# A change to a kernel

A Trainium2 kernel in raw Bass. Each change is traced through the code before it is run; then its result is given, and at the end why.

## The inputs

From the reference program:

~~~python
D_MODEL = 1024
BATCH = 1
SEQ = 256
DEPTH = 2
GRID_W = 64
CTX_LEN = 256
EPS = 1e-6
GLA_HEADS = 4
GLA_DV = D_MODEL // 2 // GLA_HEADS
GLA_DK = GLA_DV // 2
GLA_RANK = 16
GLA_NORMALIZER = 16.0
GLA_CHUNK = 64
CONV_CH = D_MODEL // 2
CONV_WIDTH = 31
ATT_HEAD_DIM = 128
ATT_HEADS = D_MODEL // ATT_HEAD_DIM
ATT_KV_HEADS = max(1, ATT_HEADS // 4)
ATT_BLOCK = 128
ROPE_THETA = 10000.0
MOE_GROUPS = 4
MOE_EXPERTS_PER_GROUP = 4
MOE_EXPERTS = MOE_GROUPS * MOE_EXPERTS_PER_GROUP
MOE_TOP_K = 2
MOE_HIDDEN = D_MODEL // 2
N_EVEN = (DEPTH + 1) // 2
N_ODD = DEPTH // 2
EVEN_SPLITS = [GLA_HEADS * GLA_DK, GLA_HEADS * GLA_DK, GLA_HEADS * GLA_DV, GLA_HEADS * GLA_DV,
               GLA_RANK, GLA_RANK, CONV_CH, CONV_CH]
EVEN_IN = int(sum(EVEN_SPLITS))
EVEN_MIX = GLA_HEADS * GLA_DV + CONV_CH
ODD_IN = (ATT_HEADS + 2 * ATT_KV_HEADS) * ATT_HEAD_DIM
ODD_MIX = ATT_HEADS * ATT_HEAD_DIM
kernel_name = "hybrid_gla_conv_gqa_hmoe_dit"
~~~

The reference program's inputs, by name, type and shape:

~~~text
x: float32 [1, 256, 1024]
c: float32 [1, 1024]
ctx: float32 [1, 256, 1024]
c_ctx: float32 [1024]
ada_w: float32 [2, 1024, 6144]
ada_b: float32 [2, 6144]
even_w_in: float32 [1, 1024, 2592]
even_dec_w_f: float32 [1, 16, 256]
even_dec_b_f: float32 [1, 256]
even_dec_w_b: float32 [1, 16, 256]
even_dec_b_b: float32 [1, 256]
even_gla_norm_g: float32 [1, 128]
even_conv_w: float32 [1, 31, 1, 512]
even_conv_b: float32 [1, 512]
even_conv_norm_g: float32 [1, 512]
even_conv_norm_b: float32 [1, 512]
even_w_out: float32 [1, 1024, 1024]
odd_w_in: float32 [1, 1024, 1536]
odd_q_norm_g: float32 [1, 128]
odd_k_norm_g: float32 [1, 128]
odd_w_out: float32 [1, 1024, 1024]
moe_w_group: float32 [2, 1024, 4]
moe_b_group: float32 [2, 4]
moe_w_router: float32 [2, 1024, 4, 4]
moe_b_router: float32 [2, 4, 4]
moe_w_gate: float32 [2, 16, 1024, 512]
moe_w_up: float32 [2, 16, 1024, 512]
moe_w_down: float32 [2, 16, 512, 1024]
final_norm_g: float32 [1024]
~~~

## The kernel

This version passes the check below. Parts that the changes do not touch are left out, as marked.

~~~python
from contextlib import ExitStack
import numpy as np
import concourse.bass as bass
from concourse import mybir
ALU = mybir.AluOpType
ACT = mybir.ActivationFunctionType
F32 = mybir.dt.float32
I32 = mybir.dt.int32
U32 = mybir.dt.uint32
AX_X = mybir.AxisListType.X
P = 128
D = 1024
KC = D // P
NT = 4
NLAT = 2
# ... lines 16 to 24 left out
NEXP, EPG = 16, 4
HID = 512
HC = HID // P
CAP = (96, 64)
MAXOV = 10
assert max((2 * n * P - 2) // cap for n, cap in zip((NT, NLAT), CAP)) == MAXOV
NTL = NEXP + MAXOV + 1
NE = (NEXP + 1, NEXP)
EPS = 1e-6
NO_TOKEN = 2 * NT * P
# ... lines 35 to 38 left out
C_EPS, C_W4, C_E, C_OVI, C_TOK, C_SEL = 896, 897, 901, 917, 933, 937
# ... lines 40 to 42 left out
C_END = C_SUM + NEXP + EPG
A_Q, A_K, A_V, A_R, A_U, A_MIX = 0, 1024, 2048, 4096, 6144, 6144 + NPT * 2 * SEG
A_END = A_MIX + 4096
M_H2, M_XG, M_XT, M_HID, M_HT, M_Y, M_SM = 0, 2048, 4096, 6144, 7168, 8192, 10240
# ... lines 47 to 109 left out
    after = range(len(freed), len(freed) + 3)
    return [slot[b] for b in freed] + [k % SLOTS for k in after], [nth[b] for b in freed]
def hybrid_dit(nc, A, out):
# ... lines 113 to 116 left out
    with ctx:
# ... lines 118 to 120 left out
        def sem(name):
            if name not in sems:
                sems[name] = ctx.enter_context(nc.semaphore(name))
            return sems[name]
# ... lines 125 to 130 left out
        cst = sb("cst", [P, C_END])
# ... lines 132 to 137 left out
        ps = ctx.enter_context(nc.psum_tensor("ps", [P, 8, 512], F32))
# ... lines 139 to 144 left out
        def view(o, *dims):
            n = int(np.prod(dims))
            v = ar[:, o:o + n]
            if len(dims) == 2:
                v = v.rearrange("p (a b) -> p a b", a=dims[0])
            if len(dims) == 3:
                v = v.rearrange("p (a b c) -> p a b c", a=dims[0], b=dims[1])
            return v
# ... lines 153 to 175 left out
        h2s, xg, xgT = view(M_H2, 2, D), view(M_XG, 2, D), view(M_XT, 2, KC, P)
        hid, hidT, yb = view(M_HID, 2, HID), view(M_HT, 2, HC, P), view(M_Y, 2, D)
        yg = [hflat[:, 0:2048].rearrange("p (k n) -> p k n", k=2), modrow, view(M_XT, 2, D), view(M_HID, 2, D)]
        last_mix = view(M_H2, 3, 512)
        q_tok, kv_tok = view(O_Q, 2, D), view(O_KV, NT, 512)
        qhT, khT = view(O_QT, HEADS, 256), view(O_KT, KV, 512)
        prob, probT = view(O_P, 2, 512), view(O_PT, 2, NT, 256)
        ohT = view(O_O, HEADS, 256)
        rt = view(O_PT, 4, 512)
# ... lines 185 to 192 left out
        R = {k: small(NT * n) for k, n in dict(
            gm=1, ge=4, gx=4, gs=1, pg=1, eq=4, sc=4, mx=1, ohg=4, el=4, m1=1, oh1=4, e2=4, m2=1,
            oh2=4, dd=1, ex=1, dn=1, rd=1, M12=32, MM=20, t12=32, lower=32,
# ... lines 196 to 198 left out
        tile_hot = small(2 * NT * NTL)
        slot_hot = view(M_Y, 2 * NT, P)
        last_hot = small(NT * CAP[0]).rearrange("p (j n) -> p j n", j=NT)
        last_w, not_now = small(2 * NT), small(2 * NT)
        logitsT = view(M_Y + 2 * NT * P, 512)
        w1, w2 = sm[:, 0:4], sm[:, 4:8]
        key_rows, key_diag = view(M_H2, 8, P), view(M_H2 + 8 * P, 8, P)
        half = 2 * NLAT * NTL
        assert half + NTL + 9 <= 2 * NT * NTL
        slot_col, key_cols = tile_hot[:, half:half + NTL], tile_hot[:, half + NTL:half + NTL + 8]
# ... lines 209 to 215 stand in the diff
        idx = sm[:, 24:24 + NTL].bitcast(I32)
        idxc = sm[:, 24 + NTL:26 + NTL].bitcast(I32)
        ov_n = sm[0:1, 53:54].bitcast(I32)
        ov_e = sm[0:1, 54:54 + MAXOV].bitcast(I32)
        assert 26 + NTL <= 53 and 54 + MAXOV <= 64
# ... lines 221 to 247 left out
                eng.wait_ge(sem("block_used"), at["ein", 0, kind] + 1)
# ... lines 249 to 254 left out
                eng.wait_ge(sem("block_used"), at["oin", 0, {"kv": 2, "q0": 0, "q1": 1}[OUNITS[u][0]]] + 1)
# ... lines 256 to 261 left out
                eng.wait_ge(sem("block_used"), at["eout" if l == 0 else "oout", 0, h] + 1)
            else:
                eng.wait_ge(sem("res_ps"), (0 if l == 0 else 2 * (NT - 1)) + (n - 1) * h + j + 1)
        def wait_expert(eng, kind, l, e):
            if isinstance(e, int):
# ... lines 267 to 270 left out
                eng.wait_ge(sem("block_used"), at[kind, l, e] + 1)
            else:
                eng.wait_ge(sem("block_used"), 3 * e + (at[kind, l, 2] - 5))
# ... lines 274 to 276 left out
        def xgt_copy(l, p, k):
            n = CAP[l]
# ... lines 279 to 283 left out
        IDX_BANK = (0, 3)
# ... lines 285 to 291 left out
        def store_y(tile, p, done):
            to = y_rows.rearrange("(t s) n -> t s n", s=CAP[0])[tile, :, :]
            nc.scalar.dma_start(to[:, 0:768], yb[0:CAP[0], p, 0:768]).then_inc(done, 16)
            nc.scalar.dma_start(to[:, 768:D].rearrange("(g q) n -> q g n", g=3),
                                yb[CAP[0]:P, p, 0:768].rearrange("q (g n) -> q g n", g=3)).then_inc(done, 16)
# ... lines 297 to 303 stand in the diff
            return (2 * (s // 3) + r) if l == 0 else s // 3
        MOD_AT = {(0, 0): (0, 4, 0), (0, 1): (KC * 4, 8, 2), (1, 0): (KC * 12, 12, 0), (1, 1): (KC * 12, 12, 6)}
        def mod(l, w, scale, c, r):
# ... lines 307 to 315 left out
        def xn_of(k):
            return view(O_O, 2, D) if k == 2 else xn
        def turn_bank(l, j):
            return 4 + 2 * (j % 2) if l == 0 else 4
        NORM = {(0, 0): (0, NT), (0, 1): (1, NT), (1, 0): (2, NT), (1, 1): (3, NLAT)}
        MS = {0: 1, 1: 2, 2: 2 + NT, 3: 5 + 2 * NT}
        MS_HEADS = 2 + 2 * NT
        MS_END = 5 + 2 * NT + NLAT
        SQBASE = {0: 0, 1: NT, 2: 2 * NT, 3: 3 * NT}
        NBASE = {1: 0, 2: NT, 3: 2 * NT}
        @block.sync
        def _(sp):
# ... lines 328 to 353 left out
                    sp.wait_ge(sem("block_used"), k - SLOTS + 1)
# ... lines 355 to 357 left out
            sp.dma_start(cst[:, :], A["consts"]).then_inc(sem("consts_in"), 16)
# ... lines 359 to 367 left out
                        sp.wait_ge(sem("block_used"), i0 + k - SLOTS + 1 + SLOTS * t)
# ... lines 369 to 387 left out
                            sp.wait_ge(sem("block_used"), i0 + k - SLOTS + 1)
# ... lines 389 to 403 left out
            sp.wait_ge(sem("out_stored"), 16 * NLAT)
        @block.tensor
        def _(pe):
            def mm(o, l, r, start=True, stop=True):
                return nc.tensor.matmul(o, l, r, start=start, stop=stop)
# ... lines 409 to 421 left out
                m.then_inc(sem("block_used"), 1)
            def ada_turn(g, bank):
                pe.wait_ge(sem("ada_added"), 2 * g + 2)
                w = 2 * ADA_GROUPS[g][2]
                for c in range(KC):
                    dims = modrow_of(g)[:, c * P:(c + 1) * P] if g == 0 else modrow_of(g)[:, c::KC]
                    m = mm(ps[:, bank, w * c:w * c + w], dims, cst[:, C_SEL:C_SEL + w])
                m.then_inc(sem("mod_cols"), 1)
            def gate_broadcast(l, s):
                col = C_SEL + 2 * (s - ADA_GROUPS[l + 1][1])
                for r in ((0, 1) if l == 0 else (0,)):
# ... lines 433 to 439 stand in the diff
                pe.wait_ge(sem("silu_ready"), 1)
                pe.wait_ge(sem("consts_in"), 16)
# ... lines 442 to 455 left out
            def odd_rows_turned(j):
                q = NBASE[2] + j
                pe.wait_ge(sem("xn_ready"), q + 1)
                for h in range(2):
                    pe.wait_ge(sem("hT_act" if h == 0 else "hT_dve"), q)
                    for cc in range(4):
                        m = nc.tensor.transpose(ps[:, 2 + h, cc * P:(cc + 1) * P], xn_of(2)[:, j % 2, 4 * h + cc::KC], ident)
                    m.then_inc(sem("xnT"), 1)
            def rows_turned(l, j):
                k = NORM[l, 1][0]
                q = NBASE[k] + j
                pe.wait_ge(sem("xn_ready"), q + 1)
                if l == 0 and j == 0:
                    pe.wait_ge(sem("gate_taken"), 8)
                for h in range(2):
                    if l == 1 and j >= 1:
                        pe.wait_ge(sem("hT_act" if h == 0 else "hT_dve"), q)
                    elif j >= 2:
                        pe.wait_ge(sem("hT_act" if h == 0 else "hT_dve"), q - 1)
# ... lines 475 to 478 left out
            def logits(l, j):
                q = NBASE[NORM[l, 1][0]] + j
                pe.wait_ge(sem("hT_act"), q + 1)
                pe.wait_ge(sem("hT_dve"), q + 1)
# ... lines 483 to 506 left out
            def gate_lines():
                pe.wait_ge(sem("z_ready"), 2)
                pe.wait_ge(sem("par_taken"), 1)
                for j in range(NT):
                    mm(ps[:, 4 + j, :], z_all[:, j * P:(j + 1) * P], dec_w).then_inc(sem("gate_lin"), 1)
# ... lines 512 to 544 left out
                m.then_inc(sem("block_used" if n == 3 else "proj"), 1)
# ... lines 546 to 664 left out
            def out_proj(l, blocks, operand, n_tiles, base):
                for h in range(2):
                    i = blocks[h]
                    arrived(pe, i)
                    for j in range(n_tiles):
                        u = n_tiles * h + j
                        if u >= 4:
                            pe.wait_ge(sem("res_taken"), base + u - 3)
                        for c in range(KC):
                            m = mm(ps[:, u % 4, :], operand(c, j), blk(i)[:, c, :], c == 0, c == KC - 1)
                        m.then_inc(sem("block_used" if j == n_tiles - 1 else "res_ps"), 1)
                        if h == 1:
                            beside_out(l, j)
            def even_out():
                pe.wait_ge(sem("conv_ready"), NPT)
                pe.wait_ge(sem("gate_taken"), 4)
                i = at["eout", 0, 0]
                arrived(pe, i)
                for c in (4, 5, 6, 7, 0, 1, 2, 3):
                    if c == 0:
                        gate_broadcast(0, 5)
# ... lines 686 to 691 left out
                            m.then_inc(sem("block_used" if j == NT - 1 else "res_ps"), 1)
# ... lines 693 to 696 left out
                for j in range(NT):
                    pe.wait_ge(sem("res_taken"), j + 1)
                    for c in range(KC):
                        m = mm(ps[:, j, :], mix[:, c, j * P:(j + 1) * P], blk(i)[:, c, :], c == 0, c == KC - 1)
                    m.then_inc(sem("block_used" if j == NT - 1 else "res_ps"), 1)
                    beside_out(0, j)
            def rows_and_router(l):
                n = NORM[l, 1][1]
# ... lines 705 to 715 stand in the diff
                    for j in tiles:
                        m = mm(ps[:, 1, 32 * j:32 * j + 20], logitsT[:, j * P:(j + 1) * P], cst[:, C_SUM:C_SUM + 20])
                    return m
                def residual_placed(j):
                    for h in range(2):
                        nc.tensor.matmul(acc(j, h), ident, x[:, j, h * 512:(h + 1) * 512], start=True, stop=False,
                                         skip_group_check=True)
# ... lines 723 to 737 stand in the diff
                M = R["MM"]
                end = 256 + 16 * (n + 1)
                for d in range(n + 1):
# ... lines 741 to 758 stand in the diff
                    bank, o = (3 + c // 4, (c % 4) * n) if l == 0 else (2, c * n)
                    m = nc.tensor.transpose(ps[:, bank, o:o + n], xg[0:n, p, c * P:(c + 1) * P], ident[0:n, 0:n])
                return m
            def do_product(l, p, up, w):
                bank = 1 if up else 0
                for c in range(KC):
                    if l == 0:
                        for g in range(3):
                            m = mm(ps[32 * g:32 * g + 32, bank, 0:3 * P], xgT[:, p, c, 32 * g:32 * g + 32],
# ... lines 768 to 774 left out
                    for g in range(2):
                        m = mm(ps[64 * g:64 * g + 64, bank, 0:256], xgT[:, p, c, 0:64],
# ... lines 777 to 786 left out
            def do_down(l, p, w):
                if l == 0:
                    def tokens(g, c):
                        return hidT[:, p, c, 32 * g:32 * g + 32] if c < 3 else hidT[:, p, g, 96:128]
                    for c in range(HC):
                        for g in range(3):
                            mm(ps[32 * g:32 * g + 32, 5, :], tokens(g, c), w[:, c, 0:512], c == 0, c == HC - 1)
# ... lines 794 to 797 left out
                    for c in range(HC):
                        for g in range(3):
                            mm(ps[32 * g:32 * g + 32, 6, 0:256], tokens(g, c), w[:, c, 512:768], c == 0, c == HC - 1)
                        m = mm(ps[96:128, 6, 0:256], tokens(2, c), w[:, c, 768:D], c == 0, c == HC - 1)
                    return m
                for c in range(HC):
                    for h in range(2):
                        m = mm(ps[64 * h:64 * h + 64, Y_BANK, :], hidT[:, p, c % 2, 64 * (c // 2):64 * (c // 2) + 64],
# ... lines 806 to 812 stand in the diff
                               j == 0, j == NLAT - 1)
                m.then_inc(sem("xgT_ps"), 1)
            def xt(l, e, p):
                pe.wait_ge(sem(f"xg_in{p}"), 16 * (XGB[l][p] + 1 - l * (1 - p)) + 8 * (e - p))
                if not (isinstance(e, int) and e == 0 and l == 0):
                    pe.wait_ge(sem("xgT_act"), EB[l] + e)
                    pe.wait_ge(sem("xgT_dve"), e if l == 0 else EB[1])
                if l == 1:
                    if not (isinstance(e, int) and e < 2):
# ... lines 822 to 824 left out
            def gate_up(l, e, p, i, t, up):
# ... lines 826 to 830 left out
                if not (isinstance(e, int) and e == 0 and l == 0):
                    pe.wait_ge(sem("hid_ready" if up else "silu_done"), EB[l] + e)
                do_product(l, p, up, blk(i)).then_inc(sem("block_used"), 1)
            def hidden_t(l, e, p):
                pe.wait_ge(sem("hid_ready"), EB[l] + e + 1)
                if not (isinstance(e, int) and e == 0 and l == 0):
                    pe.wait_ge(sem("hidT_ready"), EB[l] + e)
                do_hidden_t(l, p).then_inc(sem("hidT_ps"), 1)
            def down(l, e, p, i, t):
                pe.wait_ge(sem(f"block_in{SLOT[i]}"), 16 * NTH[i] + 16 * t)
                pe.wait_ge(sem("hidT_ready"), EB[l] + e + 1)
                if not (isinstance(e, int) and e == 0):
# ... lines 843 to 846 left out
                do_down(l, p, wd).then_inc(sem("block_used"), 1)
# ... lines 848 to 856 left out
            def key_spread():
                pe.wait_ge(sem("mix_src"), 2)
                pe.wait_ge(sem("hid_ready"), EB[1] + 1)
                mm(ps[:, 1, :], ones, key_diag[:, 0:4, :].rearrange("p a b -> p (a b)"))
                mm(ps[:, 3, :], ones, key_diag[:, 4:8, :].rearrange("p a b -> p (a b)")).then_inc(sem("mix_src_ps"), 1)
            def last_turned():
                pe.wait_ge(sem("mix_src"), 1)
                for j in range(NT):
                    nc.tensor.transpose(ps[0:96, 7, j * P:(j + 1) * P], last_hot[:, j, 0:96], ident)
                    for g, b in enumerate((7, 5, 6)):
                        m = mm(ps[96:P, b, j * P:(j + 1) * P], last_hot[:, j, 32 * g:32 * g + 32], ident)
                m.then_inc(sem("mix_src_ps"), 1)
            def mix_rows(j):
# ... lines 870 to 875 left out
                mm(ps[:, b, :], last_mix[0:96, 0, cols], yb[0:96, 0, 0:512])
                mm(ps[:, b + 1, 0:256], last_mix[0:96, 0, cols], yb[0:96, 0, 512:768])
                for g in range(3):
                    m = mm(ps[:, b + 1, 256:512], last_mix[96:P, g, cols], yb[96:P, 0, 256 * g:256 * g + 256], g == 0, g == 2)
                m.then_inc(sem("mixed"), 1)
            def experts(l):
# ... lines 882 to 888 stand in the diff
                    last_turned()
                else:
                    key_spread()
                def step(e, p, i, t, last=False):
                    gate_up(l, e, p, i, t, False)
                    if isinstance(e, int) and e == 1:
# ... lines 895 to 955 left out
            def odd_mixer():
# ... lines 957 to 959 left out
                for u, (kind, j) in enumerate(OUNITS):
                    if kind == "kv":
                        pe.wait_ge(sem("hT_act"), NBASE[2] + j + 1)
                        pe.wait_ge(sem("hT_dve"), NBASE[2] + j + 1)
# ... lines 964 to 970 left out
                    m.then_inc(sem("block_used" if oproj_last(u) else "oproj"), 1)
# ... lines 972 to 992 left out
                def score(u):
# ... lines 994 to 996 left out
                    mm(ps[:, u % 3, :], qhT[:, h, j * P:(j + 1) * P], khT[:, h // 4, :]).then_inc(sem("score_ps"), 1)
# ... lines 998 to 1033 left out
        def _(act):
            chain = [0]
            def link(ins):
                chain[0] += 1
                ins.then_inc(sem("act_chain"), 1)
                act.wait_ge(sem("act_chain"), chain[0])
            A_ = nc.scalar.activation
            def gates(l, sections=(2, 5)):
                for s in sections:
                    for r in ((0, 1) if l == 0 else (0,)):
                        for h in range(2):
                            act.wait_ge(sem("gate_rows"), gate_unit(l, s, r, h) + 1)
                            to, bank = gb[:, gate_slot(l, s, r), h * 512:(h + 1) * 512], GATE_BANK[l, s][h]
                            if (l, s) == (1, 5):
                                A_(gb[64 * h:64 * h + 64, 1, 0:512], ps[64 * h:64 * h + 64, bank, :], ACT.Copy)\
                                    .then_inc(sem("gate_taken"), 1)
                            else:
                                A_(to, ps[:, bank, :], ACT.Copy).then_inc(sem("gate_taken"), 1)
            def mod_taken(g, bank):
                act.wait_ge(sem("mod_cols"), g + 1)
                o, w = MOD_AT[ADA_GROUPS[g][0], (0, 1, 0)[g]][:2]
                A_(modT[:, o:o + KC * w], ps[:, bank, 0:KC * w], ACT.Copy).then_inc(sem("mod_taken"), 1)
# ... lines 1056 to 1076 left out
            def modulated(l, w, j, bank):
                q = NBASE[NORM[l, w][0]] + j
                act.wait_ge(sem("xnT"), 2 * q + 1)
                for cc in range(4):
                    r = 0 if j < NLAT else 1
                    ins = A_(hT[:, cc, j * P:(j + 1) * P], ps[:, bank, cc * P:(cc + 1) * P], ACT.Identity,
                             bias=mod(l, w, 0, cc, r), scale=mod(l, w, 1, cc, r))
                ins.then_inc(sem("hT_act"), 1)
            def row_root(k, j):
                act.wait_ge(sem("sq_done"), SQBASE[k] + j)
                if j >= 2:
                    act.wait_ge(sem("xnT"), 2 * (NBASE[k] + j - 1))
# ... lines 1089 to 1091 left out
            def tail_norm(l):
                k, n = NORM[l, 1]
                for j in range(n):
                    act.wait_ge(sem("x_added"), (2 * NT if l else 0) + n + j + 1)
# ... lines 1096 to 1110 stand in the diff
                       .then_inc(sem(f"h2_stored{j % 2}"), 16)
            def router(l):
                act.wait_ge(sem("g_shift"), l + 1)
                A_(R["gx"][:, 0:4 * NORM[l, 1][1]], R["ge"][:, 0:4 * NORM[l, 1][1]], ACT.Exp).then_inc(sem("g_exp"), 1)
                act.wait_ge(sem("e_shift"), l + 1)
                A_(R["ex"][:, 0:NORM[l, 1][1]], R["dd"][:, 0:NORM[l, 1][1]], ACT.Exp).then_inc(sem("e_exp"), 1)
            def xgt_half(l, e, p):
                act.wait_ge(sem("xgT_ps"), EB[l] + e + 1)
                wait_expert(act, "u", l, e - 2)
                A_(*xgt_copy(l, p, 0), ACT.Copy).then_inc(sem("xgT_act"), 1)
            def silu(l, e, p):
                wait_expert(act, "g", l, e)
                if not (isinstance(e, int) and e < 2 and l == 0):
                    act.wait_ge(sem("hidT_ps"), EB[l] + e - 1)
                A_(hid[:, p, 0:hid_width(l)], ps[:, 0, 0:hid_width(l)], ACT.Silu).then_inc(sem("silu_done"), 1)
            def y_half(e, p):
                wait_expert(act, "d", 0, e)
                y_free(act, e, p)
                A_(*y_copy(p, 0), ACT.Copy).then_inc(sem("y_act"), 1)
                if isinstance(e, int) and e == LAST:
# ... lines 1131 to 1134 left out
            def last_taken():
# ... lines 1136 to 1138 left out
                A_(last_mix[0:96, 0, :], ps[0:96, 7, :], ACT.Copy).then_inc(sem("mix_src_taken"), 1)
                for g, b in enumerate((7, 5, 6)):
                    A_(last_mix[96:P, g, :], ps[96:P, b, :], ACT.Copy).then_inc(sem("mix_src_taken"), 1)
# ... lines 1142 to 1210 left out
            def decays(pt):
                for d in range(2):
# ... lines 1213 to 1215 left out
                    A_(lastS[:, 2 * pt + d, :], end, ACT.Copy).then_inc(sem("last_ready"), 1)
# ... lines 1217 to 1230 left out
            def outputs_taken(pt):
                for hh in range(2):
                    h = 2 * pt + hh
                    act.wait_ge(sem("o_sum"), h + 1)
                    A_(mix[:, h, :], ps[:, O_BANK[pt][hh], :], ACT.Copy).then_inc(sem("o_copied"), 1)
# ... lines 1236 to 1248 left out
            def even_mixer():
# ... lines 1250 to 1288 left out
                act.wait_ge(sem("gate_taken"), 8)
            def odd_mixer():
# ... lines 1291 to 1299 left out
                for u, (kind, j) in enumerate(OUNITS):
                    wait_oproj(act, u)
                    dst = kv_tok[:, j, :] if kind == "kv" else q_tok[:, j, (0 if kind == "q0" else 512):][:, 0:512]
                    A_(dst, ps[:, u % 2, :], ACT.Copy).then_inc(sem("oproj_taken"), 1)
# ... lines 1304 to 1321 left out
                for kv in range(KV):
                    act.wait_ge(sem("qkT_ps"), kv + 1)
                    A_(khT[:, kv, :], ps[:, 4 + kv, :], ACT.Copy).then_inc(sem("qkT_taken"), 1)
                for h4 in range(2):
                    for j in range(NLAT):
                        act.wait_ge(sem("qkT_ps"), KV + 2 * h4 + j + 1)
                        A_(qhT[:, 4 * h4:4 * h4 + 4, j * P:(j + 1) * P],
                           ps[:, 6 + j, :].rearrange("p (a b) -> p a b", a=4), ACT.Copy).then_inc(sem("qkT_taken"), 1)
# ... lines 1330 to 1344 left out
            def prob_t(v):
# ... lines 1346 to 1349 left out
                A_(probT[:, h % 2, :, j * P:(j + 1) * P], ps[:, 3 + v % 2, :].rearrange("p (c n) -> p c n", c=NT), ACT.Copy)\
                    .then_inc(sem("probT_taken"), 1)
            def head_out(h):
                act.wait_ge(sem("oh_ps"), h + 1)
                A_(ohT[:, h, :], ps[:, 5 + h % 2, 0:256], ACT.Copy).then_inc(sem("oh_taken"), 1)
            for j in range(NT):
                src = A["x"] if j < NLAT else A["ctx"]
                act.dma_start(x[:, j, :], src[0, (j % 2) * P:(j % 2 + 1) * P, :]).then_inc(sem(f"x_in{j}"), 16)
            act.wait_ge(sem("c_in"), 32)
            act.wait_ge(sem("silu_zero"), 1)
            A_(silu_c[:, :, 10:12], c_cols[:, :, :].rearrange("p r c -> p c r"), ACT.Silu).then_inc(sem("silu_ready"), 1)
# ... lines 1361 to 1373 stand in the diff
            for j in range(NLAT):
                act.wait_ge(sem("sq_done"), SQBASE[3] + NLAT + j)
                A_(hflat[:, j * D:(j + 1) * D], ps[:, 4 + 2 * j:6 + 2 * j, :].rearrange("p a b -> p (a b)"), ACT.Square,
# ... lines 1377 to 1379 left out
            for j in range(NLAT):
# ... lines 1381 to 1383 left out
        def _(dve):
            chain = [0]
            def link(ins):
                chain[0] += 1
                ins.then_inc(sem("dve_chain"), 1)
                dve.wait_ge(sem("dve_chain"), chain[0])
            V = nc.vector
            def ada_added(g):
# ... lines 1392 to 1394 left out
                for h in range(2):
                    dve.wait_ge(sem("block_used"), ada_last(g, h) + 1)
                    row = modrow_of(g)[:, h * 512:(h + 1) * 512]
                    V.scalar_tensor_tensor(row, ps[:, ADA_BANK[g] + h, :], cst[:, C_ADD + g:C_ADD + g + 1], row,
# ... lines 1399 to 1420 left out
            def modulated(l, w, j, bank):
# ... lines 1422 to 1427 left out
                ins.then_inc(sem("hT_dve"), 1)
# ... lines 1429 to 1462 left out
            def row_norm(k, j):
# ... lines 1464 to 1468 left out
                if k == 2 and j >= 2:
                    dve.wait_ge(sem("xnT"), 2 * (NBASE[k] + j) - 2)
                V.tensor_scalar(xn_of(k)[:, j % 2, :], x[:, j, :], rstd[:, j:j + 1], None, ALU.mult)\
                    .then_inc(sem("xn_ready"), 1)
            def router(l):
                n = NORM[l, 1][1]
# ... lines 1475 to 1479 left out
                def r16(name):
                    return R[name][:, 0:16 * n].rearrange("p (j k) -> p j k", k=16)
                def b4(name):
                    return R[name][:, 0:n].unsqueeze(2).to_broadcast([P, n, 4])
                def first_one(dst, name):
                    w4 = cst[:, C_W4:C_W4 + 4].unsqueeze(1).to_broadcast([P, n, 4])
                    link(V.tensor_tensor(r4("sc"), r4(name), w4, ALU.mult))
                    link(V.tensor_reduce(r("mx"), r4("sc"), AX_X, ALU.max))
                    link(V.tensor_tensor(r4(dst), r4("sc"), b4("mx"), ALU.is_equal))
# ... lines 1489 to 1492 left out
                link(V.memset(R["MM"][:, 16 * n:16 * n + 16], 0.0))
                dve.wait_ge(sem("logits_ps"), first + n)
                V.tensor_copy(logitsT[:, (n - 1) * P:n * P], ps[:, 0, (n - 1) * P:n * P]).then_inc(sem("logitsT"), 1)
                dve.wait_ge(sem("logits"), l + 1)
# ... lines 1497 to 1504 stand in the diff
                first_one("ohg", "eq")
                t16 = r16("tmp").rearrange("p j (g e) -> p j g e", g=4)
                link(V.tensor_tensor(t16, lgv[:, :, 4:20].rearrange("p j (g e) -> p j g e", g=4),
                                     r4("ohg").unsqueeze(3).to_broadcast([P, n, 4, 4]), ALU.mult))
                link(V.tensor_reduce(r4("el"), t16.rearrange("p j g e -> p j e g"), AX_X, ALU.add))
                link(V.tensor_reduce(r("m1"), r4("el"), AX_X, ALU.max))
                link(V.tensor_tensor(r4("eq"), r4("el"), b4("m1"), ALU.is_equal))
# ... lines 1512 to 1515 left out
                link(V.tensor_tensor(r4("eq"), r4("e2"), b4("m2"), ALU.is_equal))
# ... lines 1517 to 1522 left out
                def over_experts(ap):
                    return ap.unsqueeze(1).unsqueeze(1).to_broadcast([P, 2, n, 16])
                for k, o in enumerate(("oh1", "oh2")):
                    link(V.tensor_tensor(r32("M12")[:, k].rearrange("p j (g e) -> p j g e", g=4),
                                         r4("ohg").unsqueeze(3).to_broadcast([P, n, 4, 4]),
                                         r4(o).unsqueeze(2).to_broadcast([P, n, 4, 4]), ALU.mult))
                V.tensor_tensor(r16("MM"), r32("M12")[:, 0], r32("M12")[:, 1], ALU.add).then_inc(sem("chosen"), 1)
                experts_row = over_experts(cst[:, C_E:C_E + 16])
                link(V.tensor_tensor(r32("t12"), r32("M12"), experts_row, ALU.mult))
                link(V.tensor_reduce(r12("ek"), r32("t12"), AX_X, ALU.add))
                V.tensor_scalar(r12("ne"), r12("ek"), -1.0, float(NEXP - 1), ALU.mult, ALU.add)
                link(V.tensor_tensor(r32("lower"), experts_row, r12("ek").unsqueeze(3).to_broadcast([P, 2, n, 16]), ALU.is_lt))
                dve.wait_ge(sem("ranks"), l + 1)
                cap = CAP[l]
                thr = cst[:, C_THR + MAXOV * l:C_THR + MAXOV * (l + 1)].unsqueeze(1)
# ... lines 1538 to 1553 stand in the diff
                V.tensor_reduce(r12("xk"), r32("t12"), AX_X, ALU.add)
                link(V.tensor_reduce(R["kk"][:, 0:2 * n], ct, AX_X, ALU.add))
                V.scalar_tensor_tensor(r12("sl"), r12("kk"), -float(cap), r12("r12"), ALU.mult, ALU.add)
# ... lines 1557 to 1560 left out
                th = tile_hot[:, 0:2 * n * NTL].rearrange("p (t k) -> p t k", t=2 * n)
                th4 = tile_hot[:, 0:2 * n * NTL].rearrange("p (k j t) -> p k j t", k=2, t=NTL)
                V.tensor_tensor(slot_hot[:, 0:2 * n, :], ps[:, 1, 384:512].unsqueeze(1).to_broadcast([P, 2 * n, P]),
                                R["sl"][:, 0:2 * n].unsqueeze(2).to_broadcast([P, 2 * n, P]), ALU.is_equal)
                if l == 1:
                    V.tensor_scalar(slot_col, ps[:, 1, 384:384 + NTL], 64.0, float(NO_TOKEN), ALU.mult, ALU.add)
                link(V.tensor_tensor(th, ps[:, 1, 384:384 + NTL].unsqueeze(1).to_broadcast([P, 2 * n, NTL]),
                                     R["tile"][:, 0:2 * n].unsqueeze(2).to_broadcast([P, 2 * n, NTL]), ALU.is_equal))
                V.tensor_tensor(th4, th4, cst[:, C_TOK:C_TOK + n].unsqueeze(1).unsqueeze(3).to_broadcast([P, 2, n, NTL]),
                                ALU.mult).then_inc(sem("slots_ready"), 1)
                py = r12("py") if l == 0 else key_cols[:, 0:4].rearrange("p (k j) -> p k j", k=2)
                link(V.scalar_tensor_tensor(py, r12("tile"), float(cap), r12("sl"), ALU.mult, ALU.add))
                if l == 1:
# ... lines 1574 to 1581 stand in the diff
                    return R[name][:, 0:n]
                dve.wait_ge(sem("g_exp"), l + 1)
                link(V.tensor_reduce(r("gs"), R["gx"][:, 0:4 * n].rearrange("p (j k) -> p j k", k=4), AX_X, ALU.add))
                link(V.reciprocal(r("pg"), r("gs")))
                dve.wait_ge(sem("e_exp"), l + 1)
                link(V.tensor_scalar(r("dn"), r("ex"), 1.0, None, ALU.add))
                link(V.reciprocal(r("rd"), r("dn")))
                link(V.tensor_tensor(w1[:, 0:n], r("pg"), r("rd"), ALU.mult))
                link(V.tensor_tensor(w2[:, 0:n], w1[:, 0:n], r("ex"), ALU.mult))
                if l == 0:
# ... lines 1592 to 1594 left out
                    V.tensor_scalar(last_w, R["tile"], float(LAST), None, ALU.is_equal)
                    link(V.tensor_scalar(not_now, R["tile"], float(EARLY), None, ALU.is_ge))
                    link(V.scalar_tensor_tensor(posy_early, not_now, 4096.0, R["py"], ALU.mult, ALU.add))
                    link(V.scalar_tensor_tensor(not_now, R["tile"], float(EARLY), last_w, ALU.is_lt, ALU.add))
# ... lines 1599 to 1603 left out
                    hot = slot_hot[:, :, 0:CAP[0]]
                    link(V.tensor_tensor(hot, hot, last_w.unsqueeze(2).to_broadcast([P, 2 * NT, CAP[0]]), ALU.mult))
                    V.tensor_tensor(last_hot, slot_hot[:, 0:NT, 0:CAP[0]], slot_hot[:, NT:2 * NT, 0:CAP[0]], ALU.add)\
# ... lines 1607 to 1621 left out
                if l == 1:
                    link(V.tensor_copy(key_cols[:, 4:8].rearrange("p (k j) -> p k j", k=2),
                                       sm[:, 0:8].rearrange("p (k j) -> p k j", k=2)[:, :, 0:n]))
                    for b in range(2):
                        dve.wait_ge(sem(f"h2_stored{b}"), 8 * (NT + NLAT))
                    V.tensor_tensor(key_diag, ident.unsqueeze(1).to_broadcast([P, 8, P]),
                                    key_cols.unsqueeze(2).to_broadcast([P, 8, P]), ALU.mult).then_inc(sem("mix_src"), 1)
# ... lines 1629 to 1728 left out
            def residual(l, n_tiles, base):
                for h in range(2):
                    for j in range(n_tiles):
# ... lines 1732 to 1734 left out
                        if l == 0 and u == 0:
                            dve.wait_ge(sem("gate_taken"), 4)
                        V.tensor_tensor(res[:, u % 2, :], ps[:, u % 4, :], gb[:, slot, h * 512:(h + 1) * 512], ALU.mult)\
                            .then_inc(sem("res_taken"), 1)
                        dve.wait_ge(sem("res_taken"), base + u + 1)
                        V.tensor_tensor(x[:, j, h * 512:(h + 1) * 512], x[:, j, h * 512:(h + 1) * 512], res[:, u % 2, :],
                                        ALU.add).then_inc(sem("x_added"), 1)
                        if h == 1:
                            tail_norm(l, j)
                dve.wait_ge(sem("x_added"), base + 2 * n_tiles)
# ... lines 1745 to 1926 left out
            for j in range(NLAT):
                dve.wait_ge(sem("sq_done"), SQBASE[3] + NLAT + j + 1)
# ... lines 1929 to 1935 left out
        def _(pool):
            chain = [0]
            def link(ins):
                chain[0] += 1
                ins.then_inc(sem("pool_chain"), 1)
                pool.wait_ge(sem("pool_chain"), chain[0])
            G = nc.gpsimd
            def ada_bias(g):
# ... lines 1944 to 1946 left out
                link(G.memset(modrow_of(g), 0.0))
                if g == 2:
                    for t in range(EARLY, NEXP + MAXOV):
                        pool.dma_start(y_rows[t * CAP[0]:(t + 1) * CAP[0], :], modrow[0:CAP[0], 0, :])\
# ... lines 1951 to 1955 left out
            def router_params(l):
                wv = w_rt.rearrange("p (c k) -> p c k", k=32)
                link(G.memset(w_rt, 0.0))
# ... lines 1959 to 1962 left out
                pool.dma_start(r_bias[:, 0:4], A["moe_b_group"][l:l + 1, :].to_broadcast([P, 4])).then_inc(sem("router_in"), 16)
                pool.dma_start(r_bias[:, 4:20], A["moe_b_router"][l:l + 1].rearrange("a g e -> a (g e)").to_broadcast([P, 16]))\
                    .then_inc(sem("router_in"), 16)
# ... lines 1966 to 1979 stand in the diff
                G.indirect_dma_start(xg[0:CAP[l], p, :], None, h2_rows,
                                     bass.IndirectOffsetOnAxis(ap=idxc[0:CAP[l], p:p + 1], axis=0),
                                     bounds_check=NT * P - 1, oob_is_err=False)\
                    .then_inc(sem(f"xg_in{p}"), 16)
            def overflow(l):
                first = 1 - l
                n = pool.value_load(ov_n, min_val=0, max_val=MAXOV)
                with pool.If(n > first):
# ... lines 1988 to 1994 left out
                    with pool.Fori(first, n) as k:
                        t = k - first
                        G.tensor_copy(idxc[:, b:b + 1], idx[:, bass.ds(k + NEXP, 1)]).then_inc(sem(f"ov_col{l}"), 1)
                        pool.wait_ge(sem(f"ov_col{l}"), t + 1)
                        pool.sem_inc(sem("waits_passed"), 1)
                        G.indirect_dma_start(xg[0:CAP[l], b, :], None, h2_rows,
                                             bass.IndirectOffsetOnAxis(ap=idxc[0:CAP[l], b:b + 1], axis=0),
# ... lines 2002 to 2005 left out
            def y_cleared(j):
                link(G.memset(yg[j].rearrange("p k n -> p (k n)"), 0.0))
            def y_gather(j, rows):
# ... lines 2009 to 2026 left out
                        pool.wait_ge(sem("block_used"), at["u" if j == 2 else "d", 0, LAST] + 1)
# ... lines 2028 to 2031 left out
            link(G.memset(par_rows, 0.0))
            link(G.memset(dec_w, 0.0))
            link(G.memset(z_all[32:33, :], 1.0))
            pool.sem_inc(sem("z_ready"), 1)
            G.memset(u_in[:, :, :, :].rearrange("p a b c -> p (a b c)"), 0.0).then_inc(sem("u_zero"), 1)
# ... lines 2037 to 2048 left out
            def gathers(l):
                if l == 0:
# ... lines 2051 to 2056 stand in the diff
                with pool.Fori(0, NEXP // 2 - 1) as t:
                    gather(l, 2 * t + 2, 0)
                    gather(l, 2 * t + 3, 1)
# ... lines 2060 to 2066 left out
            for dst, src in ((gb[:, 2, :], A["final_norm_g"].rearrange("(a n) -> a n", a=1).to_broadcast([P, D])),
                             (gb[:, 3, 0:P], A["odd_q_norm_g"].to_broadcast([P, P])),
                             (gb[:, 3, P:2 * P], A["odd_k_norm_g"].to_broadcast([P, P]))):
# ... lines 2070 to 2092 left out
~~~

## The check

Each version is built for the chip and then run in the instruction-level simulator with its race detector on. The run must end, and the outputs must be finite and agree with the reference within bounds. A version can fail by a data race, a semaphore race, a deadlock, NaN or inf, wrong values, a read of memory that it has not written, or a refusal by the build. The simulator fills memory that was never written with NaN and refuses most reads of bytes that still belong to an earlier tile.

## Change 1, to the kernel above

~~~diff
--- before.py
+++ after.py
@@ -209,7 +209,8 @@
         slot_of = tile_hot[:, half + NTL + 8:half + NTL + 9]
         mixw = hid[:, :, 256:512]
         pick = hidT[:, 0, 2, :].rearrange("p (j n) -> p j n", j=NLAT)
-        count_row, place = hidT[:, 0, 3, 0:CAP[1]], hidT[:, 1, 3, 0:NLAT]
+        count_row, place = hidT[:, 0, 3, 0:CAP[0]], hidT[:, 1, 3, 0:2 * NT]
+        first_hot = view(M_HID, 2, NT * CAP[0])
         key_hit = yb[:, :, 512:1024]
         posy, posy_early = sm[:, 16:24].bitcast(I32), sm[:, 8:16].bitcast(I32)
         EARLY = NEXP - 2
@@ -297,7 +298,9 @@
         def y_free(eng, e, p):
             if not (isinstance(e, int) and e < 2):
                 eng.wait_ge(sem(f"y_stored{p}"), 16 * e - 16 * p)
-        GATE_BANK = {(0, 2): (0, 2), (0, 5): (5, 7), (1, 2): (6, 7), (1, 5): (6, 7)}
+        GATE_BANK = {(0, 2): (0, 2), (0, 5): (5, 7), (1, 2): (5, 6), (1, 5): (7, 1)}
+        FIRST_IDX_BANK = (0, 4)
+        H2_BANK = ((2, 4, 2, 6), (2, 2))
         def gate_unit(l, s, r, h):
             return (4 * (s // 3) + 2 * r + h) if l == 0 else 8 + 2 * (s // 3) + h
         def gate_slot(l, s, r):
@@ -433,7 +436,7 @@
                     for h in range(2):
                         k = gate_unit(l, s, r, h)
                         if k >= 2:
-                            pe.wait_ge(sem("gate_taken"), k - 1)
+                            pe.wait_ge(sem("gate_taken"), k - 1 if l == 0 else 8)
                         mm(ps[:, GATE_BANK[l, s][h], :], cst[:, col + r:col + r + 1].to_broadcast([P, P]),
                            modrow_of(l + 1)[:, h * 512:(h + 1) * 512]).then_inc(sem("gate_rows"), 1)
             def first_norm():
@@ -705,11 +708,12 @@
                 def rows(tiles):
                     for j in tiles:
                         q = (NT if l else 0) + j
-                        if q:
-                            pe.wait_ge(sem("h2_act"), q)
+                        if j:
+                            pe.wait_ge(sem("h2_act"), q - 1 + l)
                         for h in range(2):
+                            pe.wait_ge(sem("hT_act" if h == 0 else "hT_dve"), NBASE[NORM[l, 1][0]] + j + 1)
                             for cc in range(4):
-                                m = nc.tensor.transpose(ps[:, 2 + h, cc * P:(cc + 1) * P],
+                                m = nc.tensor.transpose(ps[:, H2_BANK[l][j] + h, cc * P:(cc + 1) * P],
                                                         hT[:, 4 * h + cc, j * P:(j + 1) * P], ident)
                         m.then_inc(sem("h2_ps"), 1)
                 def expert_sums(tiles):
@@ -723,15 +727,20 @@
                 if l == 1:
                     pe.wait_ge(sem("x_added"), 2 * NT + 2 * NLAT)
                     residual_placed(1)
+                else:
+                    pe.wait_ge(sem("x_added"), 2 * NT)
+                rows([0])
                 rows_turned(l, n - 1)
                 logits(l, n - 2)
+                if l == 0:
+                    rows([1])
                 pe.wait_ge(sem("logitsT"), 2 * l + 1)
                 expert_sums(range(n - 1))
                 logits(l, n - 1)
                 mm(ps[:, 1, 384:512], ones, cst[:, C_TRI:C_TRI + P])
                 pe.wait_ge(sem("logitsT"), 2 * l + 2)
                 expert_sums([n - 1]).then_inc(sem("logits"), 1)
-                rows(range(min(n, 2)))
+                rows(range(2 - l, n))
                 if l == 1:
                     residual_placed(0)
                 pe.wait_ge(sem("chosen"), l + 1)
@@ -741,18 +750,26 @@
                     m = nc.tensor.matmul(ps[:, 1, 256 + 16 * d:end], cst[:, C_TRI:C_TRI + P] if d == 0 else ones,
                                          M[:, 0:16 * (n + 1 - d)], start=d == 0, stop=d == n, skip_group_check=True)
                 m.then_inc(sem("ranks"), 1)
-                rows(range(2, n))
                 if l == 1:
                     pe.wait_ge(sem("h2_act"), NT + NLAT)
                     first_picked()
+                else:
+                    for e in range(2):
+                        pe.wait_ge(sem("picked"), e + 1)
+                        for j in range(NT):
+                            m = mm(ps[0:CAP[0], FIRST_IDX_BANK[e], 0:1], first_hot[:, e, j * CAP[0]:(j + 1) * CAP[0]],
+                                   cst[:, C_TOK + j:C_TOK + j + 1], j == 0, j == NT - 1)
+                        m.then_inc(sem("idx_ps"), 1)
+                    pe.wait_ge(sem("h2_act"), NT)
+                    gate_broadcast(1, 2)
                 pe.wait_ge(sem("slots_ready"), l + 1)
                 for k in range(2 * n):
                     m = mm(ps[:, IDX_BANK[l], 0:NTL], slot_hot[:, k, :], tile_hot[:, k * NTL:(k + 1) * NTL],
                            k == 0, k == 2 * n - 1)
                 m.then_inc(sem("idx_ps"), 1)
                 if l == 0:
-                    gate_broadcast(1, 2)
                     gate_broadcast(1, 5)
+                    pe.wait_ge(sem("idx_ready"), 2)
             def do_xt(l, p):
                 n = CAP[l]
                 for c in range(KC):
@@ -806,7 +823,7 @@
                                w[:, c, h * 512:(h + 1) * 512], c == 0, c == HC - 1)
                 return m
             def first_picked():
-                pe.wait_ge(sem("picked"), 1)
+                pe.wait_ge(sem("picked"), 3)
                 for c in range(KC):
                     for j in range(NLAT):
                         m = mm(ps[:, 2, CAP[1] * c:CAP[1] * (c + 1)], h2s[:, j, c * P:(c + 1) * P], pick[:, j, :],
@@ -882,7 +899,10 @@
                 pe.wait_ge(sem("h2_act"), NT + NLAT if l else NT)
                 if l == 0:
                     xt(l, 0, 0)
+                    pe.wait_ge(sem("idx_ready"), 3)
                 gate_up(l, 0, 0, at["g", l, 0], 0, False)
+                if l == 0:
+                    pe.wait_ge(sem("gate_taken"), 12)
                 gate_up(l, 0, 0, at["u", l, 0], 0, True)
                 xt(l, 1, 1)
                 if l == 0:
@@ -1096,15 +1116,16 @@
                     row_root(k, j)
                     if j:
                         modulated(l, 1, j - 1, turn_bank(l, j - 1))
+                rows(l, [0])
                 modulated(l, 1, n - 1, turn_bank(l, n - 1))
-            def rows(l):
-                k, n = NORM[l, 1]
-                for j in range(n):
+                rows(l, range(1, n))
+            def rows(l, tiles):
+                for j in tiles:
                     q = NT * l + j
                     act.wait_ge(sem("h2_ps"), q + 1)
                     if j >= 2:
                         act.wait_ge(sem(f"h2_stored{j % 2}"), 16 * (j // 2))
-                    A_(h2s[:, j % 2, :], ps[:, 2:4, :].rearrange("p a b -> p (a b)"), ACT.Copy)\
+                    A_(h2s[:, j % 2, :], ps[:, H2_BANK[l][j]:H2_BANK[l][j] + 2, :].rearrange("p a b -> p (a b)"), ACT.Copy)\
                         .then_inc(sem("h2_act"), 1)
                     act.wait_ge(sem("h2_act"), q + 1)
                     act.dma_start(h2_rows[j * P:(j + 1) * P, :], h2s[:, j % 2, :])\
@@ -1361,13 +1382,11 @@
             first_norm()
             even_mixer()
             tail_norm(0)
-            rows(0)
             router(0)
             gates(1)
             experts(0)
             odd_mixer()
             tail_norm(1)
-            rows(1)
             router(1)
             experts(1)
             act.wait_ge(sem("summed"), 1)
@@ -1497,8 +1516,7 @@
                 dve.wait_ge(sem("router_in"), 64 * (l + 1))
                 link(V.tensor_tensor(lgv, ps[:, 1, 0:32 * n].rearrange("p (j k) -> p j k", k=32)[:, :, 0:20],
                                      r_bias.unsqueeze(1).to_broadcast([P, n, 20]), ALU.add))
-                if l == 1:
-                    V.tensor_scalar(count_row, ps[:, 1, 384:384 + CAP[1]], 1.0, None, ALU.add)
+                V.tensor_scalar(count_row[:, 0:CAP[l]], ps[:, 1, 384:384 + CAP[l]], 1.0, None, ALU.add)
                 link(V.tensor_reduce(r("gm"), lgv[:, :, 0:4], AX_X, ALU.max))
                 V.tensor_tensor(r4("ge"), lgv[:, :, 0:4], b4("gm"), ALU.subtract).then_inc(sem("g_shift"), 1)
                 link(V.tensor_tensor(r4("eq"), lgv[:, :, 0:4], b4("gm"), ALU.is_equal))
@@ -1538,16 +1556,25 @@
                 cc = cmp_c.rearrange("p (e k) -> p e k", e=NEXP)
                 ct = cmp_t[:, 0:2 * n * MAXOV].rearrange("p (t k) -> p t k", t=2 * n)
                 ranks = ps[:, 1, 256:256 + 16 * n].rearrange("p (j e) -> p j e", e=16)
-                if l == 1:
-                    link(V.scalar_tensor_tensor(place, ranks[:, :, 0], 1.0, r16("MM")[:, :, 0], ALU.add, ALU.mult))
-                    V.tensor_tensor(pick, count_row.unsqueeze(1).to_broadcast([P, NLAT, CAP[1]]),
-                                    place.unsqueeze(2).to_broadcast([P, NLAT, CAP[1]]), ALU.is_equal).then_inc(sem("picked"), 1)
+                place_of = place[:, 0:2 * n].rearrange("p (e j) -> p e j", e=2)
+                link(V.scalar_tensor_tensor(place_of.rearrange("p e j -> p j e"), ranks[:, :, 0:2], 1.0, r16("MM")[:, :, 0:2],
+                                            ALU.add, ALU.mult))
+                for e in range(2 - l):
+                    hot = pick if l == 1 else first_hot[:, e, :].rearrange("p (j n) -> p j n", j=NT)
+                    V.tensor_tensor(hot, count_row[:, 0:cap].unsqueeze(1).to_broadcast([P, n, cap]),
+                                    place_of[:, e, :].unsqueeze(2).to_broadcast([P, n, cap]), ALU.is_equal)\
+                        .then_inc(sem("picked"), 1)
                 ranks = ranks.unsqueeze(1).to_broadcast([P, 2, n, 16])
                 V.tensor_tensor(r32("t12"), r32("M12"), ranks, ALU.mult)
                 link(V.tensor_tensor(cc, ps[:, 1, 256 + 16 * n:272 + 16 * n].unsqueeze(2).to_broadcast([P, NEXP, MAXOV]),
                                      thr.to_broadcast([P, NEXP, MAXOV]), ALU.is_gt))
                 V.tensor_reduce(r12("r12"), r32("t12"), AX_X, ALU.add)
                 link(V.tensor_reduce(nov, cc, AX_X, ALU.add))
+                if l == 0:
+                    for e in range(2):
+                        dve.wait_ge(sem("idx_ps"), e + 1)
+                        V.tensor_scalar(idx[0:cap, e:e + 1], ps[0:cap, FIRST_IDX_BANK[e], 0:1], float(NO_TOKEN), None, ALU.add)\
+                            .then_inc(sem("idx_ready"), 1)
                 V.tensor_tensor(r32("t12"), r32("lower"), over_experts(nov), ALU.mult)
                 link(V.tensor_tensor(ct, R["r12"][:, 0:2 * n].unsqueeze(2).to_broadcast([P, 2 * n, MAXOV]),
                                      thr.to_broadcast([P, 2 * n, MAXOV]), ALU.is_ge))
@@ -1574,8 +1601,10 @@
                     link(V.scalar_tensor_tensor(slot_of, cst[:, C_LO + P - 1:C_LO + P], -64.0, cst[:, C_TOK:C_TOK + 1],
                                                 ALU.mult, ALU.add))
                     link(V.tensor_scalar(slot_col, slot_col, slot_of, None, ALU.add))
-                dve.wait_ge(sem("idx_ps"), l + 1)
-                V.tensor_scalar(idx, ps[:, IDX_BANK[l], 0:NTL], float(NO_TOKEN), None, ALU.add).then_inc(sem("idx_ready"), 1)
+                dve.wait_ge(sem("idx_ps"), l + 3)
+                o = 2 - 2 * l
+                V.tensor_scalar(idx[:, o:NTL], ps[:, IDX_BANK[l], o:NTL], float(NO_TOKEN), None, ALU.add)\
+                    .then_inc(sem("idx_ready"), 1)
             def weights_and_overflow(l):
                 n = NORM[l, 1][1]
                 def r(name):
@@ -1966,14 +1995,16 @@
             def dispatch(l):
                 pool.wait_ge(sem("chosen"), l + 1)
                 link(G.memset(xg[:, :, :].rearrange("p a b -> p (a b)"), 0.0))
-                pool.wait_ge(sem("idx_ready"), l + 1)
+                pool.wait_ge(sem("idx_ready"), 1 + 3 * l)
                 for p in range(2):
                     pool.wait_ge(sem(f"h2_stored{p}"), 8 * (NT if l == 0 else NT + NLAT))
             def gather(l, e, p):
+                if l == 0 and isinstance(e, int) and e == 1:
+                    pool.wait_ge(sem("idx_ready"), 2)
                 if not (isinstance(e, int) and e < 2 and l == 0):
                     pool.wait_ge(sem("xgT_ps"), EB[l] + e - 1)
                 ex = e if isinstance(e, int) else bass.ds(e, 1)
-                G.tensor_copy(idxc[:, p:p + 1], idx[:, e:e + 1] if isinstance(e, int) else idx[:, ex])\
+                G.tensor_copy(idxc[0:CAP[l], p:p + 1], idx[0:CAP[l], e:e + 1] if isinstance(e, int) else idx[0:CAP[l], ex])\
                     .then_inc(sem("idx_col"), 1)
                 pool.wait_ge(sem("idx_col"), EB[l] + e + 1 - l)
                 pool.sem_inc(sem("waits_passed"), 1)
@@ -2051,6 +2082,7 @@
                     gather(l, 0, 0)
                 gather(l, 1, 1)
                 if l == 0:
+                    pool.wait_ge(sem("idx_ready"), 3)
                     pool.wait_ge(sem("gate_taken"), 12)
                     for j in range(2):
                         y_cleared(j)
~~~

### Trace

1. The hunks in order.
   - Views: `count_row` widens to 96 columns, `place` to 8, new `first_hot` on M_HID.
   - Banks: layer 1 gates move to (5,6) and (7,1). New `FIRST_IDX_BANK` (0,4) and `H2_BANK`.
   - `gate_broadcast`: the layer 1 wait becomes `gate_taken` 8.
   - PE `rows`: new banks, `h2_act` threshold and hT waits.
   - PE router: earlier `rows([0])` and `rows([1])`, `x_added` 8, two first-index products, `idx_ps` now 3 per layer 0, gate moves, final `idx_ready` 2.
   - `first_picked`: `picked` 3. `experts`: waits on `idx_ready` 3 and `gate_taken` 12.
   - ACT: `rows` is split into the tail norm.
   - DVE: `count_row`, `place`, picks, two early `idx` columns, then the rest.
   - Pool: `idx_ready` thresholds, copies cut to CAP rows, an added `idx_ready` 3.

2. Views. `first_hot` is 2*384 = 768 columns, 6144..6912, inside hid (6144..7168). `count_row` is 7552..7648, `pick` 7424..7552, `place` 8064..8072. `slot_hot` starts at 8192. None overlap. In layer 0 this area was conv input; `even_out` waits `conv_ready` NPT before its products, and `picked` comes much later through `x_added`, logits and ranks. Silu's first write of hid follows product g, which waits `idx_ready` 3, after PE's reads of `first_hot`.

3. Semaphore counts.
   - `picked`: 2 in layer 0, 1 in layer 1. PE waits 1, 2, then 3.
   - `idx_ps`: 1, 2, 3 in layer 0, 4 in layer 1. DVE waits 1, 2, then l+3 = 3 and 4.
   - `idx_ready`: 1, 2, 3, then 4. Pool waits 1+3l = 1 and 4.
   - Each has one producing engine working in order, so no other increment can meet a wait.

4. Layer 0 PE, first trips. `rows([0])` writes banks 2,3 after `x_added` 8, so the residual reads of all four banks are done; it also needs `hT_act` and `hT_dve` 1. `rows_turned(0,3)` uses banks 6,7 after hT counts of 2. `logits(0,2)` waits both hT counts at 3, so ACT and DVE have left banks 4,5. `rows([1])` then writes 4,5 with `h2_act` >= 0. That threshold looks empty, but tile 0 sits in other banks, so no copy needs to precede it.

5. Last trips. j=2 returns to banks 2,3 and waits `h2_act` q-1 = 1, tile 0 copied. j=3 goes to 6,7; `logits(0,3)` waited hT counts of 4, so the turn of tile 3 is consumed. j=3 also waits `h2_act` 2, tile 1 copied.

6. Can the first-index product in bank 4 meet ACT's copy of tile 1 from banks 4,5? That product follows j=3 on PE, whose wait was `h2_act` 2. The question closes there. Bank 0 held the transposed logits; DVE's last read gave `logitsT` 2, waited earlier. The Trainium skill's PSUM page asks for guarding by bank and quadrant, not address, and both banks meet that.

7. Does ACT's new order deadlock? ACT does row roots 0..3 and modulates 0..2, then waits `h2_ps` 1 before modulating tile 3. PE `rows([0])` needs `x_added` 8 and hT counts of 1 only. Tile 3's xn needs ACT's row root 3, issued before this wait. `rows([0])` stands before `rows_turned(0,3)` on PE. No cycle appears. Copies of tiles 2 and 3 wait for `h2_stored` 16, from ACT's own earlier DMAs.

8. Early writes of h2s: do they hit a live xn? The location of xn is left out. Were it the same M_H2 area, slot 0 would hold tile 2, already turned when `h2_ps` reaches 1, and tile 3 would use slot 1. h2s slot 1 is written only after `rows([1])`, behind `rows_turned(0,3)`. Nothing printed shows a clash, though the exact placement stays unseen.

9. Layer 1. PE waits `x_added` 12, places residual 1, and `rows([0])` goes to banks 2,3 with hT counts of 9. `rows_turned(1,1)` follows. `rows(range(1,2))` has q=5 and waits `h2_act` 5-1+1 = 5, exactly tile 0's copy in this layer. ACT modulates 0, copies row 0, modulates 1, copies row 1; PE has the same order. `first_picked` waits `h2_act` 6 before it writes bank 2.

10. First-index values. `place` is (rank+1) times chosen, for experts 0 and 1, stored as (e j) through a transposed view with both sides [P,n,2]. `count_row` is column sum + 1, layer 1's existing formula. One-hot times C_TOK+j (columns 933..936, before C_SEL 937) plus NO_TOKEN gives the token, and NO_TOKEN for an empty slot, out of bounds on purpose. Ranks beyond 96 match nothing and stay in overflow. The output is [96,1] from a [128,96] stationary and [128,1] moving operand, start at j=0: a legal group. In the `place` instruction only `ranks` is in PSUM, within the one-PSUM-input limit.

11. Unwritten bytes. Rows 96..127 of `idx` columns 0 and 1 are not written in layer 0. `gather` now copies `idx[0:CAP[l]]` and the DMA reads the same rows. The dynamic loop starts at expert 2 and overflow uses columns >= 16, all written in full. Gather 0 waits 1, gather 1 waits 2, the others follow `idx_ready` 3.

12. The later index product returns to bank 0. It waits `slots_ready`, which DVE gives after reading both first indices. Product g then overwrites bank 0 only after `idx_ready` 3. `xt(0,0)` writes banks 3,4: bank 3 is free by `h2_act` 4, and bank 4 by the closing `idx_ready` 2.

13. Gates. (1,2) writes 5,6 after `h2_act` 4, so tiles 1 and 3 are out. (1,5) writes 7 and 1 after `slots_ready`. Does DVE still read bank 1? The last printed layer 0 reads are in `slot_hot` and the linked `th`, both before the increment. Layer 0 reads could hide in 1607-1621, left out; the old up product into bank 1 had no visible wait on those lines either. The new `gate_taken` 12 protects the up product from ACT's read. ACT runs `gates(1)` before `experts(0)`, units 8..11 wait `gate_rows` 9..12, and PE has issued all of them first, so 12 is reached.

14. Pool clears hflat and modrow after `idx_ready` 3 and `gate_taken` 12; `h2_stored` 32 on both slots already shows that hT rows were turned. The last logits read of hT precedes the index product on PE. DVE's mid-router waits on `idx_ps` 1 and 2 depend on picks that it issued first, and PE's route there needs only `h2_act` 2, which ACT gives before its router exps.

15. Weighing. No fault was found. The riskiest new access is the first-index product in bank 4 beside ACT's tile 1 copy, closed by `h2_act` 2 in `rows` j=3; next is the gate in bank 1, closed by `slots_ready`. What remains is the placement of xn and the unprinted DVE lines. The forecast is a pass.

Verdict before the run: it passes the check (chance of passing: 86 in 100).

### Result

The version passed the check. It also gave the right result on a Trainium2 chip.

## Why change 1 passed

A near version failed with a data race:

~~~text
PsumBankConflict: PSUM bank conflict (core 0): PE WRITE(ps) and the earlier DVE READ(ps) both use PSUM bank 3, partitions 0-31, and nothing orders them: the earlier instruction is DVE instruction #268 and engine PE is only synchronized with DVE instructions through #267.
Prior Instruction I-4964 : DVE TensorTensor wait:S[block_used]>=31 out=[dt.float32@ar_set+6656:[[12528, 128], [1, 512]]] in=[dt.float32@ps_set+1536:[[4096, 128], [1, 512]], dt.float32@gb_set+1536:[[4096, 128], [1, 512]]] op=AluOpType.mult  update:S[res_taken]++1
[cut]
~~~

From that version to this one:

~~~diff
--- before.py
+++ after.py
@@ -728,4 +728,6 @@
                     pe.wait_ge(sem("x_added"), 2 * NT + 2 * NLAT)
                     residual_placed(1)
+                else:
+                    pe.wait_ge(sem("x_added"), 2 * NT)
                 rows([0])
                 rows_turned(l, n - 1)
@@ -759,4 +761,5 @@
                                    cst[:, C_TOK + j:C_TOK + j + 1], j == 0, j == NT - 1)
                         m.then_inc(sem("idx_ps"), 1)
+                    pe.wait_ge(sem("h2_act"), NT)
                     gate_broadcast(1, 2)
                 pe.wait_ge(sem("slots_ready"), l + 1)
@@ -2002,5 +2005,5 @@
                     pool.wait_ge(sem("xgT_ps"), EB[l] + e - 1)
                 ex = e if isinstance(e, int) else bass.ds(e, 1)
-                G.tensor_copy(idxc[:, p:p + 1], idx[:, e:e + 1] if isinstance(e, int) else idx[:, ex])\
+                G.tensor_copy(idxc[0:CAP[l], p:p + 1], idx[0:CAP[l], e:e + 1] if isinstance(e, int) else idx[0:CAP[l], ex])\
                     .then_inc(sem("idx_col"), 1)
                 pool.wait_ge(sem("idx_col"), EB[l] + e + 1 - l)
~~~

The tightest place is PE's early `rows([0])`, which writes `H2_BANK[0][0]` and the next bank, 2 and 3. DVE's last layer 0 residual multiply reads bank `u % 4` = 3 at u = 7. In this version PE first does `pe.wait_ge(sem("x_added"), 2 * NT)`, 8. The eighth `x_added` comes from the add after that multiply, and the add waits on its `res_taken`, so the read has ended.

The near version lacks this wait. Its message names DVE #268, a TensorTensor mult with inputs `ps_set+1536` (bank 3) and `gb_set+1536` (gate slot 1, second half), which is h = 1, j = 3, u = 7. PE was synchronized only through #267. The PE instruction is not named; likely it is the h = 1 transpose of `rows([0])`. The tile 0 `hT_act` and `hT_dve` counts of 1 do not cover tile 3's residual.

The rule comes from the message and from the Trainium skill's PSUM page: two engines on one bank and quadrant must be ordered.

`pe.wait_ge(sem("h2_act"), NT)` likely keeps the gate's bank 6 write off ACT's tile 3 copy, and the `idxc[0:CAP[l]...]` cut avoids rows 96 to 127 of `idx` columns 0 and 1 that this path leaves unwritten. The near version lacks both lines too, but its message names neither fault, and no run shown drops either line alone.

The trace in hindsight. The forecast was right. Step 4 decided it: `x_added` 8 means "the residual reads of all four banks are done", exactly the pair in the near version's message. Step 15 ranked the bank 4 product as riskiest, while the run shows the bank 3 write was the exposed one.

False in step 14: "PE's route there needs only `h2_act` 2". The same route also waits `hT_act` and `hT_dve` 4, `logitsT` 2, `chosen` 1 and `picked`; all are given earlier, so its conclusion stands.

Step 8 (xn placement), step 10 (values in `cst`) and step 13 (DVE lines 1607-1621) rested on left-out lines. The pass settles them for the simulator's inputs; the chip run confirms the right result there.

To carry over. When PE writes to PSUM are moved ahead of work that used to separate them, find the last reader of each bank on every other engine and check that a PE wait counts that very read or a later instruction ordered after it; a count for an earlier tile is not enough.
